# A change to a kernel

A Trainium2 kernel in raw Bass. Each change is traced through the code before it is run; then its result is given, and at the end why.

## The inputs

From the reference program:

~~~python
D_MODEL = 1024
BATCH = 1
SEQ = 256
DEPTH = 1
MEM_LEN = 256
EPS = 1e-6
HG_HEADS = 4
HG_FDIM = 128
HG_IDIM = 128
HG_WIDTH = HG_HEADS * HG_IDIM
GLA_HEADS = 4
GLA_KDIM = 64
GLA_VDIM = 128
GLA_WIDTH = GLA_HEADS * GLA_VDIM
GLA_GATE_RANK = 16
GLA_GATE_NORMALIZER = 16.0
MIX_WIDTH = HG_WIDTH + GLA_WIDTH
CHUNK = 64
IN_SPLITS = (HG_HEADS * HG_FDIM,
             HG_HEADS * HG_FDIM,
             HG_WIDTH,
             HG_WIDTH,
             GLA_HEADS * GLA_KDIM,
             GLA_HEADS * GLA_KDIM,
             GLA_WIDTH,
             GLA_WIDTH,
             GLA_GATE_RANK)
IN_WIDTH = sum(IN_SPLITS)
XA_HEADS = 4
XA_HDIM = D_MODEL // XA_HEADS
N_EXPERTS = 32
TOP_K = 4
D_EXPERT = D_MODEL
SWIGLU_LIMIT = 7.0
SWIGLU_ALPHA = 1.702
MOE_BLOCK = 256
kernel_name = "hybrid_hgrn2_gla_xattn_moe"
_drawn_inputs = setup_inputs
def setup_inputs(seed: int = 0) -> dict:
    key = jax.random.key(seed)
    ks = jax.random.split(key, 24)
    f32 = jnp.float32
    nrm = lambda k, shape, scale: jax.random.normal(k, shape, f32) * scale
    gain = lambda k, shape: 1.0 + 0.05 * jax.random.normal(k, shape, f32)
    L, D, E, F = DEPTH, D_MODEL, N_EXPERTS, D_EXPERT
    return {
        "x": nrm(ks[0], (BATCH, SEQ, D), 1.0),
        "mem": nrm(ks[1], (BATCH, MEM_LEN, D), 1.0),
        "norm_mix_w": gain(ks[2], (L, D)),
        "w_in": nrm(ks[3], (L, D, IN_WIDTH), D ** -0.5),
        "hg_lb_logits": nrm(ks[4], (L + 1, HG_HEADS * HG_FDIM), 0.1),
        "hg_onorm_w": gain(ks[5], (L, HG_IDIM)),
        "gla_w_gk2": nrm(ks[6], (L, GLA_GATE_RANK, GLA_HEADS * GLA_KDIM), GLA_GATE_RANK ** -0.5),
        "gla_b_gk": nrm(ks[7], (L, GLA_HEADS * GLA_KDIM), 0.1),
        "gla_onorm_w": gain(ks[8], (L, GLA_VDIM)),
        "w_out": nrm(ks[9], (L, MIX_WIDTH, D), MIX_WIDTH ** -0.5),
        "norm_xa_w": gain(ks[10], (L, D)),
        "norm_mem_w": gain(ks[11], (L, D)),
        "w_xq": nrm(ks[12], (L, D, D), D ** -0.5),
        "w_xkv": nrm(ks[13], (L, D, 2 * D), D ** -0.5),
        "w_xo": nrm(ks[14], (L, D, D), D ** -0.5),
        "norm_moe_w": gain(ks[15], (L, D)),
        "w_router": nrm(ks[16], (L, D, E), D ** -0.5),
        "b_router": nrm(ks[17], (L, E), 0.01),
        "w_gate_up": nrm(ks[18], (L, E, D, 2 * F), D ** -0.5),
        "b_gate_up": nrm(ks[19], (L, E, 2 * F), 0.01),
        "w_down": nrm(ks[20], (L, E, F, D), F ** -0.5),
        "b_down": nrm(ks[21], (L, E, D), 0.01),
        "norm_final_w": gain(ks[22], (D,)),
    }
def setup_inputs(seed=0):
    import zlib
    import numpy as np
    out = dict(_drawn_inputs(seed))
    spreads = {}
    factors = {'hg_lb_logits': 3.645,
     'norm_xa_w': 8.0,
     'b_gate_up': 8.0,
     'b_down': 8.0,
     'b_router': 3.085}
    for name, (base, spread) in spreads.items():
        noise = np.random.default_rng([zlib.crc32(name.encode()), seed]).standard_normal(out[name].shape)
        drawn = base * np.exp(spread * noise) if base else spread * noise
        out[name] = __import__('jax').numpy.asarray(drawn.astype(out[name].dtype))
    for name, factor in factors.items():
        out[name] = (out[name] * factor).astype(out[name].dtype)
    return out
~~~

## The kernel

This version passes the check below. Parts that the changes do not touch are left out, as marked.

~~~python
from contextlib import ExitStack
import numpy as np
# ... lines 3 to 8 stand in the diff
ACT = mybir.ActivationFunctionType
AX = mybir.AxisListType
P = 128
D = 1024
T = 256
NT = T // P
KT = D // P
EPS = 1e-6
CHUNK = 64
VD = 128
HEADS = 4
QT = 6
GKD = 64
# ... lines 22 to 25 left out
E = 32
TOPK = 4
LIMIT = 7.0
ALPHA = 1.702
ROWS = 64
MAXB = T // ROWS
CHUNKS = 12
GU_CHUNKS = KT
PW = 512
# ... lines 35 to 40 left out
def four(name):
    return [f"{name}{t}{h}" for t in range(2) for h in range(2)]
def level_jobs(s):
    return [f"lv{s}_h{t}" for t in range(NT if s < P else 1)] + [f"lv{s}_g{half}" for half in range(2)]
JOBS = (four("xT") + ["hf0", "hf1", "glr", "z"] + four("mT") + ["hq0", "hq1", "fT0", "fT1", "b0", "b1", "b2", "gq", "gk"]
        + ["hi0", "hi1"] + level_jobs(1) + ["gv0", "gv1"] + level_jobs(2) + ["hg0", "hg1"] + level_jobs(4)
# ... lines 47 to 60 stand in the diff
    with ctx:
        ctx.enter_context(nc.allow_non_contiguous_dma("small vectors are laid out by feature"))
        def sb(name, cols, dt=F32, rows=P):
            return ctx.enter_context(nc.sbuf_tensor(name, [rows, cols], dt))
        sem = {n: ctx.enter_context(nc.semaphore(n)) for n in SEMS}
        bank_full = [ctx.enter_context(nc.semaphore(f"bank_full{b}")) for b in range(8)]
        bank_taken = [ctx.enter_context(nc.semaphore(f"bank_taken{b}")) for b in range(8)]
        panel_in = [ctx.enter_context(nc.semaphore(f"panel_in{s}")) for s in range(SLOTS)]
        chunk_in = [ctx.enter_context(nc.semaphore(f"chunk_in{k}")) for k in range(CHUNKS)]
        banks = [ctx.enter_context(nc.psum_tensor(f"bank{b}", [P, 512], F32)) for b in range(8)]
        ring = sb("ring", CHUNKS * 2048)
        x_res_t = sb("x_res", NT * D)
        region1 = sb("region1", KT * T)
        region2 = sb("region2", KT * T)
        region3 = sb("region3", KT * T)
        region5 = sb("region5", NT * D)
        region6 = sb("region6", NT * D)
        region7 = sb("region7", 3 * QT * T)
        region10 = sb("region10", NT * D)
        r_t = sb("r_levels", 2 * QT * T)
        s_t = sb("s_matrices", 2 * HEADS * 3 * P)
        tmp_t = sb("tmp", 1024)
        row_t = sb("rows", 1024)
        ident = sb("ident", P)
# ... lines 85 to 89 left out
        cols = sb("norm_cols", 3 * KT)
        stat = sb("stat", 88)
        idx8 = sb("idx8", NT * 8, U32)
        table = sb("table", 3 * E + 1, I32, rows=1)
        def fm(t, off=0):
            return t[:, off:off + KT * T].rearrange("p (k t) -> p k t", t=T)
        def tm(t, off=0, n=D):
            return t[:, off:off + NT * n].rearrange("p (t n) -> p t n", n=n)
        small = region1
        x_res = tm(x_res_t)
        hT, yT, aT, oT = fm(region1), fm(region1), fm(region1), fm(region1)
        memT, qxT, h2T = fm(region2), fm(region2), fm(region2)
        f_tok = tm(region3, 0, 512)
# ... lines 103 to 115 stand in the diff
        bT = region7[:, 3072:4608].rearrange("p (k t) -> p k t", t=T)
# ... lines 117 to 134 stand in the diff
            return S[:, HEADS + half::2, :, :]
        g_tok = tm(s_t, 0, 768)
        e_f = tm(s_t, 1536, 512)
        l_z = tm(s_t, 2560, 256)
# ... lines 139 to 145 stand in the diff
        rstd = stat[:, 0:8]
        ssq = stat[:, 8:16]
        hsq = stat[:, 16:32].rearrange("p (t h) -> p t h", t=NT)
        hrms = stat[:, 64:80].rearrange("p (t h) -> p t h", t=NT)
        newton = stat[:, 80:88]
        dots = stat[:, 32:48].rearrange("p (t h) -> p t h", t=NT)
        nmax = stat[:, 48:56].rearrange("p (t h) -> p t h", t=NT)
        psums = stat[:, 56:64].rearrange("p (t h) -> p t h", t=NT)
        logits, chosen, gate_ex, gate_tok, rank_m = (small[:, c:c + NT * E].rearrange("p (t e) -> p t e", t=NT)
# ... lines 155 to 161 left out
        def chunk(k):
            return ring[:, k * 2048:(k + 1) * 2048]
# ... lines 164 to 168 left out
        def wait_taken(eng, job):
            n = JOBS.index(job)
            eng.wait_ge(bank_taken[n % 8], n // 8 + 1)
        def taken(ins, job):
            ins.then_inc(bank_taken[JOBS.index(job) % 8], 1)
        bank_y = [[banks[0], banks[1]], [banks[2], banks[3]]]
        bank_a, bank_g, bank_u, bank_d = banks[4], banks[5], banks[6], banks[7]
        block = ctx.enter_context(nc.Block())
        @block.sync
        def _(sp):
            for t in range(NT):
                sp.dma_start(x_res[:, t, :], A["x"][0, t * P:(t + 1) * P, :]).then_inc(sem["x_in"], 16)
            weight = {"w_in": A["w_in"], "w_xkv": A["w_xkv"], "w_out": A["w_out"], "w_xq": A["w_xq"], "w_xo": A["w_xo"]}
            for n, (name, c0, _) in enumerate(PANELS):
                if n >= SLOTS:
                    wait_full(sp, PANELS[n - SLOTS][2])
                src = weight[name][0, :, c0:c0 + PW].rearrange("(k p) n -> p k n", p=P)
                sp.dma_start(panel(n), src).then_inc(panel_in[n % SLOTS], 16)
                if n == 0:
                    sp.dma_start(mem_raw, A["mem"][0].rearrange("(t p) n -> p t n", p=P)).then_inc(sem["mem_in"], 16)
            def load_chunk(e, k):
                if k < GU_CHUNKS:
                    src = A["w_gate_up"][0, e, k * P:(k + 1) * P, :]
                    dst = chunk(k)
                else:
                    j = k - GU_CHUNKS
                    src = A["w_down"][0, e, 2 * j * P:(2 * j + 2) * P, :].rearrange("(a p) n -> p a n", p=P)
                    dst = chunk(k).rearrange("p (a n) -> p a n", a=2)
                sp.dma_start(dst, src).then_inc(chunk_in[k], 16)
# ... lines 198 to 201 left out
            wait_taken(sp, "table")
            with sp.Fori(1, E) as e:
                used = sp.value_load(table[0:1, bass.ds(e + 2 * E, 1)], min_val=0, max_val=CHUNKS * MAXB * E)
                for k in range(CHUNKS):
                    sp.wait_ge(sem["chunk_used"], used + (k + 1))
# ... lines 207 to 212 left out
        def _(pool):
            def by_feature(v):
                return v.rearrange("(k p) -> p k", p=P)
            pool.dma_start(w_mix, by_feature(A["norm_mix_w"][0])).then_inc(sem["w_mix_in"], 16)
            pool.dma_start(w_glr, A["w_in"][0, :, C_GLR:C_GLR + RANK].rearrange("(k p) n -> p k n", p=P)).then_inc(sem["glr_in"], 16)
            pool.dma_start(gk2, A["gla_w_gk2"][0]).then_inc(sem["glr_in"], 16)
            pool.dma_start(lb2, A["hg_lb_logits"].rearrange("(o a) n -> o a n", o=1).broadcast_to([P, 2, 512])).then_inc(sem["lb_in"], 16)
            pool.dma_start(gk_bias, A["gla_b_gk"].broadcast_to([P, 256])).then_inc(sem["gk_bias_in"], 16)
            steps = [0]
            def link(ins):
                steps[0] += 1
                ins.then_inc(sem["pool_step"], 1)
                pool.wait_ge(sem["pool_step"], steps[0])
# ... lines 226 to 229 left out
            link(pool.affine_select(out=tri[:, :], in_=ones[:, :], compare_op=ALU.is_ge, fill=0.0, base=0,
                                    pattern=[[1, P]], channel_multiplier=-1))
            link(pool.memset(tri[0:CHUNK, CHUNK:P], 0.0))
            link(pool.affine_select(out=strict[:, :], in_=ones[:, :], compare_op=ALU.is_gt, fill=0.0, base=0,
                                    pattern=[[1, P]], channel_multiplier=-1))
            pool.iota(iota[:, :], pattern=[[1, T]], base=0, channel_multiplier=0,
                      allow_small_or_imprecise_dtypes=True).then_inc(sem["consts_ready"], 1)
            pool.dma_start(w_mem, by_feature(A["norm_mem_w"][0])).then_inc(sem["vec_in"], 16)
            pool.dma_start(w_xa, by_feature(A["norm_xa_w"][0])).then_inc(sem["vec_in"], 16)
            pool.dma_start(onorm[:, 0:VD], A["hg_onorm_w"].broadcast_to([P, VD])).then_inc(sem["vec_in"], 16)
            pool.dma_start(onorm[:, VD:2 * VD], A["gla_onorm_w"].broadcast_to([P, VD])).then_inc(sem["vec_in"], 16)
            for n, s in enumerate(LEVELS[:-1]):
                m = masks[:, n, :].rearrange("p (b a r) -> p b a r", a=2, r=s)
                link(pool.memset(masks[:, n, :], 0.0))
                link(pool.memset(m[:, :, 1, :], 1.0))
                link(pool.affine_select(out=m[:, :, 1, :], in_=m[:, :, 1, :], compare_op=ALU.is_ge, fill=0.0, base=0,
                                        pattern=[[-2 * s, P // (2 * s)], [0, s]], channel_multiplier=1))
                pool.affine_select(out=m[:, :, 1, :], in_=m[:, :, 1, :], compare_op=ALU.is_gt, fill=0.0, base=s,
                                   pattern=[[2 * s, P // (2 * s)], [0, s]], channel_multiplier=-1).then_inc(sem["masks_ready"], 1)
            for job in ("b0", "b1", "b2"):
                wait_full(pool, job)
            pool.memset(s_t[:, :], 0.0).then_inc(sem["s_zeroed"], 1)
            wait_full(pool, "diag")
            pool.dma_start(w_router, A["w_router"][0].rearrange("(k p) n -> p k n", p=P)).then_inc(sem["router_in"], 16)
            pool.dma_start(b_router, A["b_router"].broadcast_to([P, E])).then_inc(sem["router_in"], 16)
            for job in level_jobs(64):
# ... lines 256 to 262 stand in the diff
            pool.dma_start(norm_row, A["norm_final_w"].rearrange("(o n) -> o n", o=1).broadcast_to([P, D])).then_inc(sem["final_row_in"], 16)
        @block.tensor
        def _(pe):
            done = [0]
            def begin(job):
                n = done[0]
                assert JOBS[n] == job, (JOBS[n], job)
                if n >= 8:
                    wait_taken(pe, JOBS[n - 8])
                return banks[n % 8]
            def end(ins):
                ins.then_inc(bank_full[done[0] % 8], 1)
                done[0] += 1
            def arrived(first_job_weight, c0):
                n = [p[:2] for p in PANELS].index((first_job_weight, c0))
                pe.wait_ge(panel_in[n % SLOTS], 16 * (n // SLOTS + 1))
                return panel(n)
            def transposes(prefix, src):
                for t in range(NT):
                    for h in range(2):
                        bk = begin(f"{prefix}{t}{h}")
                        for i in range(4):
                            k = 4 * h + i
                            last = pe.transpose(bk[:, i * P:(i + 1) * P], src[:, t, k * P:(k + 1) * P], ident[:, :])
                        end(last)
# ... lines 288 to 299 left out
            def level(n):
                pe.wait_ge(sem["r_ready"], n + 1)
                s = LEVELS[n]
                tiles = [(t, t) for t in range(NT)] if s < P else [(0, 1)]
# ... lines 304 to 310 left out
                for half in range(2):
                    bk = begin(f"lv{s}_g{half}")
                    for h in range(2):
                        rows = R[GKD * half:GKD * (half + 1), n % 2, HEADS + h, :]
# ... lines 315 to 428 left out
            for t in range(NT):
                for h in range(2):
# ... lines 431 to 436 left out
                    end(last)
            pe.wait_ge(sem["p_ready"], 4)
            for h in range(XH):
                bk = begin(f"pT{h}")
                for m in range(2):
                    for t in range(NT):
                        last = pe.transpose(bk[:, m * T + t * P:m * T + (t + 1) * P], probs[:, t, h, m * P:(m + 1) * P], ident[:, :])
                end(last)
            for job in ["xv00", "xv01", "xv10", "xv11"]:
                wait_taken(pe, job)
            for h in range(XH):
                wait_taken(pe, f"pT{h}")
                bk = begin(f"pv{h}")
# ... lines 450 to 452 left out
                        last = pe.matmul(bk[:, a * T:(a + 1) * T], (xv0, xv1)[h // 2][:, m, c:c + P], probsT[:, h, m, :],
                                         start=(m == 0), stop=(m == 1))
                end(last)
            for h in range(XH):
                wait_taken(pe, f"pv{h}")
            for i in range(2):
# ... lines 459 to 469 stand in the diff
                wait_taken(pe, job)
            pe.wait_ge(sem["router_in"], 32)
            bk = begin("router")
            for t in range(NT):
                for k in range(KT):
                    last = pe.matmul(bk[:, t * E:(t + 1) * E], h2T[:, k, t * P:(t + 1) * P], w_router[:, k, :],
                                     start=(k == 0), stop=(k == KT - 1))
            end(last)
            pe.wait_ge(sem["chosen_ready"], 1)
            bk = begin("rank")
            pe.matmul(bk[:, 0:E], strict[:, :], chosen[:, 0, :], start=True, stop=True)
            pe.matmul(bk[:, E:2 * E], ones[:, :], chosen[:, 0, :], start=True, stop=False)
            end(pe.matmul(bk[:, E:2 * E], strict[:, :], chosen[:, 1, :], start=False, stop=True))
            bk = begin("count")
            pe.matmul(bk[0:E, 0:1], chosen[:, 0, :], ones[:, 0:1], start=True, stop=False)
            end(pe.matmul(bk[0:E, 0:1], chosen[:, 1, :], ones[:, 0:1], start=False, stop=True))
            wait_taken(pe, "count")
            bk = begin("table")
            pe.matmul(bk[0:1, 0:E], nb_col, ident[0:E, 0:E], start=True, stop=True)
            end(pe.matmul(bk[0:1, E:2 * E], nb_col, strict[0:E, 0:E], start=True, stop=True))
            pe.wait_ge(sem["gates_ready"], 1)
            bk = begin("gT")
            for t in range(NT):
                last = pe.transpose(bk[0:E, t * P:(t + 1) * P], gate_tok[:, t, :], ident[:, :])
# ... lines 494 to 517 stand in the diff
                first = pe.value_load(table[0:1, bass.ds(e + E, 1)], min_val=0, max_val=MAXB * E)
                in_e = pe.snap(16 * e + 16)
                with pe.Fori(0, blocks) as c:
# ... lines 521 to 575 stand in the diff
                return nc.scalar.activation(out_, in_, func, **kw)
            def rows_squared(src, i, t, signal):
                fn(squares, src[:, t, :], ACT.Square, accum_out=ssq[:, i + t:i + t + 1]).then_inc(signal, 1)
                act.wait_ge(signal, t + 1)
            roots = [0]
            def root_guess(dst, mean):
                roots[0] += 1
                act.wait_ge(sem["mean_ready"], roots[0])
                fn(dst, mean, ACT.Ln).then_inc(sem["root_ln"], 1)
                act.wait_ge(sem["root_ln"], roots[0])
                fn(dst, dst, ACT.Exp, scale=-0.5).then_inc(sem["root_guess"], 1)
            def row_norm(i, t):
                root_guess(rstd[:, i + t:i + t + 1], ssq[:, i + t:i + t + 1])
            def take(job, dst, src=None, **kw):
                wait_full(act, job)
                src = bank_of(job)[:, :] if src is None else src
                taken(fn(dst, src, ACT.Copy, **kw), job)
            def tiles(job, n):
                return bank_of(job)[:, :].rearrange("p (k t) -> p k t", t=n)
# ... lines 595 to 605 left out
            fn(lb2[:, 0, :], lb2[:, 1, :], ACT.Exp).then_inc(sem["lb_exp"], 1)
# ... lines 607 to 611 left out
            fn(ez, ez, ACT.Exp).then_inc(sem["z_exp"], 1)
            act.wait_ge(sem["z_exp"], 1)
            fn(l_z, ez, ACT.Ln, bias=1.0).then_inc(sem["z_ln"], 1)
            for t in range(NT):
                act.wait_ge(sem["f_ready"], t + 1)
                fn(g_tok[:, t, 0:512], f_tok[:, t, :], ACT.Ln).then_inc(sem["lnf_ready"], 1)
            for i in range(2):
                wait_full(act, f"hq{i}")
                fn(tmp[:, i, :], bank_of(f"hq{i}")[:, :], ACT.Exp, scale=-1.0).then_inc(sem["hq_exp"], 1)
# ... lines 621 to 624 left out
            def decay(n):
                act.wait_ge(sem["r_diff"], n + 1)
                fn(R[:, n % 2], R[:, n % 2], ACT.Exp).then_inc(sem["r_exp"], 1)
            def gate_exp(name, i):
                for t in range(NT):
# ... lines 630 to 634 left out
                    fn(tmp[:, t, :], bank_of(f"{name}{t}")[:, :], ACT.Exp, scale=-1.0).then_inc(sem["gate_exp"], 1)
# ... lines 636 to 663 left out
            for t in range(NT):
                for h in range(2):
                    take(f"yT{t}{h}", yT[:, 4 * h:4 * h + 4, t * P:(t + 1) * P], tiles(f"yT{t}{h}", P))
# ... lines 667 to 672 left out
            take("xv11", xv1[:, 1, :])
            for j in range(4):
                take(f"xq{j}", qxT[:, 2 * j:2 * j + 2, :], tiles(f"xq{j}", T), scale=(D // XH) ** -0.5)
            for t in range(NT):
                for h in range(2):
                    job = f"sc{t}{h}"
                    act.wait_ge(sem["neg_max"], 2 * t + h + 1)
                    for i in range(2):
                        a = 2 * h + i
                        ins = fn(probs[:, t, a, :], bank_of(job)[:, i * T:(i + 1) * T], ACT.Exp,
                                 bias=nmax[:, t, a:a + 1], accum_out=psums[:, t, a:a + 1])
                    taken(ins, job)
            for h in range(XH):
                take(f"pT{h}", probsT[:, h], tiles(f"pT{h}", T))
            for h in range(XH):
                take(f"pv{h}", oT[:, 2 * h:2 * h + 2, :], tiles(f"pv{h}", T))
            for t in range(NT):
                for h in range(2):
                    wait_taken(act, f"xo{h}{t}")
# ... lines 692 to 698 stand in the diff
            for t in range(NT):
                act.wait_ge(sem["gate_max"], 1)
                fn(gate_ex[:, t, :], logits[:, t, :], ACT.Exp, bias=ngmax[:, t:t + 1]).then_inc(sem["gate_exps"], 1)
            take("gT", gT_sb, bank_of("gT")[0:E, 0:T])
            wait_taken(act, "table")
            with act.Fori(0, E) as e:
                blocks = act.value_load(table[0:1, bass.ds(e, 1)], min_val=1, max_val=MAXB)
                first = act.value_load(table[0:1, bass.ds(e + E, 1)], min_val=0, max_val=MAXB * E)
                with act.Fori(0, blocks) as c:
# ... lines 708 to 729 stand in the diff
            for t in range(NT):
                row_norm(0, t)
        @block.vector
        def _(dve):
            v = nc.vector
            steps = [0]
            def link(ins):
                steps[0] += 1
                ins.then_inc(sem["dve_step"], 1)
                dve.wait_ge(sem["dve_step"], steps[0])
            def tiles(job, n):
                return bank_of(job)[:, :].rearrange("p (k t) -> p k t", t=n)
            roots = [0]
            def inv_rms(dst, src, n):
                roots[0] += 1
                v.tensor_scalar(src, src, 1.0 / n, EPS, ALU.mult, ALU.add).then_inc(sem["mean_ready"], 1)
                dve.wait_ge(sem["root_guess"], roots[0])
                t = newton[:, 0:src.shape[1]]
                link(v.tensor_tensor(t, src, dst, ALU.mult))
                link(v.tensor_tensor(t, t, dst, ALU.mult))
                link(v.tensor_scalar(t, t, -0.5, 1.5, ALU.mult, ALU.add))
                link(v.tensor_tensor(dst, dst, t, ALU.mult))
            def normalise(src, i, squared, signal):
                for t in range(NT):
                    dve.wait_ge(squared, t + 1)
                    inv_rms(rstd[:, i + t:i + t + 1], ssq[:, i + t:i + t + 1], D)
                    v.tensor_scalar(xn[:, t, :], src[:, t, :], rstd[:, i + t:i + t + 1], None, ALU.mult).then_inc(signal, 1)
# ... lines 757 to 771 left out
            v.tensor_tensor(lb2[:, 1, :], lb2[:, 1, :], lb2[:, 0, :], ALU.subtract).then_inc(sem["lb_diff"], 1)
# ... lines 773 to 777 left out
            for t in range(NT):
                wait_taken(dve, f"hf{t}")
                link(over_one_plus(f_tok[:, t, :], lb2[:, 1, :], e_f[:, t, :]))
                v.tensor_tensor(f_tok[:, t, :], f_tok[:, t, :], lb2[:, 0, :], ALU.add).then_inc(sem["f_ready"], 1)
            dve.wait_ge(sem["gk_bias_in"], 16)
            wait_full(dve, "z")
            ins = v.tensor_tensor(zb, tiles("z", 256), gk_bias.unsqueeze(1).broadcast_to([P, NT, 256]), ALU.add)
            taken(ins, "z")
            wait_taken(dve, "z")
            v.scalar_tensor_tensor(ez, zb, -1.0, zb, ALU.mult, ALU.min).then_inc(sem["z_abs"], 1)
# ... lines 788 to 790 left out
            v.scalar_tensor_tensor(g_tok[:, :, 512:768], zb, 0.0, l_z, ALU.min, ALU.subtract).then_inc(sem["g_ready"], 1)
# ... lines 792 to 802 left out
            def differences(n):
# ... lines 804 to 808 left out
                if s < CHUNK:
# ... lines 810 to 813 left out
                    v.tensor_tensor(r2, b2, last, ALU.subtract).then_inc(sem["r_diff"], 1)
# ... lines 815 to 819 left out
                if s == CHUNK:
                    for c in (0, 2):
                        v.tensor_tensor(r[:, :, c, :], end_of(c), b[:, :, c, :], ALU.subtract)
                        ins = v.tensor_copy(r[:, :, c + 1, :], b[:, :, c + 1, :])
                else:
# ... lines 825 to 828 left out
                    ins = v.tensor_tensor(r[:, :, 0, :], r[:, :, 0, :], end_of(1), ALU.add)
                ins.then_inc(sem["r_diff"], 1)
            def decayed(n):
# ... lines 832 to 837 left out
                v.tensor_tensor(r2, r2, q2, ALU.mult).then_inc(sem["r_ready"], 1)
            def take_scores(n):
# ... lines 840 to 845 left out
                for half in range(2):
                    job = f"lv{s}_g{half}"
                    wait_full(dve, job)
                    src = bank_of(job)[:, :].rearrange("p (h t i) -> p h t i", h=2, t=NT)
                    taken(v.copy_predicated(S_gla(half)[:, :, 0:NT, :],
                                            mask.unsqueeze(1).unsqueeze(1).broadcast_to([P, 2, NT, P]), src), job)
            def gate(name, g):
                for t in range(NT):
# ... lines 854 to 859 left out
                    v.tensor_tensor(d4, d4, onorm[:, g * VD:(g + 1) * VD].unsqueeze(1).broadcast_to([P, HEADS, VD]),
                                    ALU.mult).then_inc(sem["gate_ready"], 1)
# ... lines 862 to 878 left out
            v.tensor_tensor(R[:, 0], qT, kT, ALU.mult).then_inc(sem["r_ready"], 1)
            wait_taken(dve, "diag")
            for t in range(NT):
                for g, group in enumerate("hg"):
                    job = f"o{t}{group}"
                    wait_full(dve, job)
                    for h in range(HEADS):
                        hh = g * HEADS + h
                        ins = v.scalar_tensor_tensor(o_tok[:, t, hh * VD:(hh + 1) * VD], v_tok[:, t, hh * VD:(hh + 1) * VD],
# ... lines 888 to 896 left out
                v.tensor_tensor(ot, ot, gates[:, t, :], ALU.mult).then_inc(sem["y_ready"], 1)
            def add_rows(prefix):
                for h in range(2):
                    for t in range(NT):
# ... lines 901 to 903 left out
                        taken(v.tensor_tensor(dst, dst, bank_of(job)[:, :], ALU.add), job)
# ... lines 905 to 907 left out
            for t in range(NT):
                for h in range(2):
                    wait_full(dve, f"sc{t}{h}")
                    v.tensor_reduce(nmax[:, t, 2 * h:2 * h + 2], tiles(f"sc{t}{h}", T), AX.X, ALU.max,
                                    negate=True).then_inc(sem["neg_max"], 1)
            for t in range(NT):
                for h in range(2):
                    wait_taken(dve, f"sc{t}{h}")
                    r = psums[:, t, 2 * h:2 * h + 2]
                    link(v.reciprocal(r, r))
                    p2 = probs[:, t, 2 * h:2 * h + 2, :]
                    v.tensor_tensor(p2, p2, r.unsqueeze(2).broadcast_to([P, 2, T]), ALU.mult).then_inc(sem["p_ready"], 1)
            add_rows("xo")
            dve.wait_ge(sem["moe_row_in"], 16)
            for t in range(NT):
                dve.wait_ge(sem["x2_squared"], t + 1)
# ... lines 924 to 929 stand in the diff
                                  b_router.unsqueeze(1).broadcast_to([P, NT, E]), ALU.add), "router")
            wait_taken(dve, "router")
            for t in range(NT):
                link(v.max(top8[:, t, :], logits[:, t, :]))
            v.tensor_scalar(ngmax, top8[:, :, 0], -1.0, None, ALU.mult).then_inc(sem["gate_max"], 1)
            for t in range(NT):
                link(v.max_index(idx8[:, t * 8:(t + 1) * 8], top8[:, t, :], logits[:, t, :]))
            link(v.tensor_copy(idxf, idx8[:, :].rearrange("p (t e) -> p t e", t=NT)))
            for r in range(TOPK):
                for t in range(NT):
                    if r == 0:
                        ins = v.tensor_scalar(chosen[:, t, :], iota[:, 0:E], idxf[:, t, r:r + 1], None, ALU.is_equal)
                    else:
                        ins = v.scalar_tensor_tensor(chosen[:, t, :], iota[:, 0:E], idxf[:, t, r:r + 1], chosen[:, t, :],
                                                     ALU.is_equal, ALU.add)
                    if (r, t) != (TOPK - 1, NT - 1):
# ... lines 946 to 953 stand in the diff
            link(v.reciprocal(gsum, gsum))
            v.tensor_tensor(gate_tok, gate_tok, gsum.unsqueeze(2).broadcast_to([P, NT, E]), ALU.mult).then_inc(sem["gates_ready"], 1)
            wait_full(dve, "count")
            count = bank_of("count")[0:E, 0:1]
            link(v.tensor_scalar(nb_col, count, float(ROWS), 1.0, ALU.is_gt, ALU.add))
            for m in range(2, MAXB):
                ins = v.scalar_tensor_tensor(nb_col, count, float(m * ROWS), nb_col, ALU.is_gt, ALU.add)
                if m < MAXB - 1:
                    link(ins)
            taken(ins, "count")
            wait_full(dve, "rank")
            ins = v.scalar_tensor_tensor(rank_m, bank_of("rank")[:, 0:NT * E].rearrange("p (t e) -> p t e", e=E), 1.0, chosen,
                                         ALU.add, ALU.mult)
            taken(ins, "rank")
            wait_taken(dve, "rank")
            link(v.tensor_scalar(rank_m, rank_m, -1.0, None, ALU.add))
            wait_full(dve, "table")
            rows = bank_of("table")[0:1, 0:2 * E]
            link(v.tensor_copy(table_f[0:1, 0:2 * E], rows))
            v.tensor_copy(table[0:1, 0:2 * E], table_f[0:1, 0:2 * E])
            link(v.tensor_scalar(table_f[0:1, 2 * E:3 * E], table_f[0:1, E:2 * E], float(CHUNKS), -float(CHUNKS), ALU.mult, ALU.add))
# ... lines 975 to 1014 stand in the diff
                    dst = x_res[:, t, h * 512:(h + 1) * 512]
                    v.tensor_tensor(dst, dst, bank_y[t][h][:, :], ALU.add).then_inc(sem["out_summed"], 1)
            dve.wait_ge(sem["final_row_in"], 16)
            for t in range(NT):
                dve.wait_ge(sem["out_squared"], t + 1)
                inv_rms(rstd[:, t:t + 1], ssq[:, t:t + 1], D)
                v.scalar_tensor_tensor(xn[:, t, :], x_res[:, t, :], rstd[:, t:t + 1], norm_row, ALU.mult,
                                       ALU.mult).then_inc(sem["out_ready"], 1)
_INS = ["x", "mem", "norm_mix_w", "w_in", "hg_lb_logits", "hg_onorm_w", "gla_w_gk2", "gla_b_gk", "gla_onorm_w", "w_out",
        "norm_xa_w", "norm_mem_w", "w_xq", "w_xkv", "w_xo", "norm_moe_w", "w_router", "b_router", "w_gate_up",
        "b_gate_up", "w_down", "b_down", "norm_final_w"]
def kernel(**inputs):
# ... lines 1027 to 1034 left out
    out = nc.dram_tensor("out_0", (1, T, D), F32, kind="ExternalOutput").ap()
# ... lines 1036 to 1038 left out
~~~

## The check

Each version is built for the chip and then run in the instruction-level simulator with its race detector on. The run must end, and the outputs must be finite and agree with the reference within bounds. A version can fail by a data race, a semaphore race, a deadlock, NaN or inf, wrong values, a read of memory that it has not written, or a refusal by the build. The simulator fills memory that was never written with NaN and refuses most reads of bytes that still belong to an earlier tile. The race detector takes semaphore waits and drains, with what follows from them, as order. Queue order serves between TensorE's matmuls and transposes, except in the row-tile case below; on another engine it does not order a compute instruction's write after an earlier compute instruction's read, whatever the distance. It also counts as data races, when nothing orders them, two engines on one PSUM bank and 32-partition quadrant, reads included; two matmuls from different row tiles of one tiling mode into one bank and quadrant; and two Pool instructions in which different Q7 cores both read or both write the same 16 partitions, the cores being counted from each operand's start partition. A wait on an engine's compute instruction covers its earlier compute instructions. Most reads of SBUF or PSUM bytes last written under another tensor's name are refused, padding included.

## Change 1, to the kernel above

~~~diff
--- before.py
+++ after.py
@@ -3,6 +3,7 @@
 import concourse.bass as bass
 from concourse import mybir
 F32 = mybir.dt.float32
+BF16 = mybir.dt.bfloat16
 I32 = mybir.dt.int32
 U32 = mybir.dt.uint32
 ALU = mybir.AluOpType
@@ -47,14 +48,14 @@
         + ["gg0", "gg1"] + level_jobs(8) + ["xk0", "xk1"] + level_jobs(16) + ["xk2", "xk3"] + level_jobs(32)
         + level_jobs(64) + ["xv00", "xv01"] + level_jobs(128) + ["diag", "o0h", "o0g", "o1h", "o1g", "xv10"]
         + four("yT") + four("out") + ["xv11"] + four("aT") + ["xq0", "xq1", "xq2", "xq3"] + four("sc")
-        + ["pT0", "pT1", "pT2", "pT3", "pv0", "pv1", "pv2", "pv3"] + four("xo") + ["bias"] + four("eT")
+        + ["pT0", "pT1", "pT2", "pT3", "pv0", "pv1", "pv2", "pv3"] + four("xo") + four("eT")
         + ["router", "rank", "count", "table", "gT"])
 SEMS = """x_in w_mix_in mem_in vec_in lb_in glr_in gk_bias_in router_in moe_row_in final_row_in bias_in
  consts_ready masks_ready s_zeroed x_squared x_normed mem_squared mem_normed lb_diff lb_exp f_ready lnf_ready
  z_abs z_exp z_ln g_ready hq_exp k_ready r_diff r_exp r_ready gate_exp gate_ready y_ready x1_squared x1_normed
  neg_max p_exp p_ready x2_squared h2_ready gate_max gate_exps chosen_ready nb_ready gates_ready up_gated mean_ready root_ln root_guess
- dve_step pool_step swiglu_step sel_ready xb_psum xb_ready yb0_psum yb0_ready comb_psum
- comb_ready yb1_psum yb1_ready gate_done g_clamped sig_ready act_ready selg_ready chunk_used yT_ready
+ dve_step pool_step sel_ready xb_psum xb_ready comb_psum comb_ready gate_done
+ g_clamped u_clamped sig_ready act_ready selg_ready chunk_used actT_psum actT_ready yb_ready
  scattered out_summed out_squared out_ready stored""".split()
 def build(nc, A, out):
     ctx = ExitStack()
@@ -103,13 +104,14 @@
         zb = tm(region3, 1024, 256)
         ez = tm(region3, 1536, 256)
         xkT = fm(region3)
-        b_gu_raw = region3[0:E, 0:2 * D]
+        b_gu = region3[:, 0:2 * D]
         mem_raw, v_tok = tm(region5), tm(region5)
         probs = region5[:, :].rearrange("p (t h m) -> p t h m", t=NT, h=XH)
         b_down_sb = region5[0:E, 0:D]
         lb2 = region6[:, 0:1024].rearrange("p (a n) -> p a n", a=2)
         squares = region6[:, 1024:2048]
         gates = tm(region6)
+        rest = tm(region6)
         probsT = region6[:, :].rearrange("p (h m t) -> p h m t", h=XH, m=2)
         qT = region7[:, 0:1536].rearrange("p (k t) -> p k t", t=T)
         kT = region7[:, 1536:3072].rearrange("p (k t) -> p k t", t=T)
@@ -117,18 +119,18 @@
         w_glr = region7[:, 3072:3200].rearrange("p (k n) -> p k n", n=RANK)
         gk2 = region7[0:RANK, 3200:3456]
         glrT = region7[0:RANK, 3456:3712]
-        sel = region7[:, 0:128].rearrange("p (t r) -> p t r", t=NT)[:, :, 0:ROWS]
-        selg = region7[:, 128:256].rearrange("p (t r) -> p t r", t=NT)[:, :, 0:ROWS]
-        xbT = region7[:, 256:256 + KT * ROWS].rearrange("p (k r) -> p k r", r=ROWS)
-        combT = region7[0:ROWS, 768:768 + T]
-        act_t, g_t, u_t, sg_t, yT_sb = (region7[:, c:c + KT * ROWS].rearrange("p (k r) -> p k r", r=ROWS)
-                                        for c in range(1024, 3584, 512))
-        yb = region7[0:ROWS, 3584:3584 + D]
+        sel = region7[:, 0:NT * ROWS // 2].bitcast(BF16).rearrange("p (t r) -> p t r", t=NT)
+        one_hot = region7[:, 64:64 + ROWS]
+        selg = region7[:, 128:384].rearrange("p (t r) -> p t r", t=NT)
+        combT = region7[:, 384:640]
+        xbT, actT = (region7[:, c:c + KT * ROWS].rearrange("p (k r) -> p k r", r=ROWS) for c in (640, 1152))
+        act_t, g_t, u_t, sg_t, yb = (region7[:, c:c + 512] for c in range(1664, 4224, 512))
         w_router = region7[:, 1024:1280].rearrange("p (k n) -> p k n", n=E)
         b_router = region7[:, 1280:1280 + E]
         gT_sb = region7[0:E, 1536:1536 + T]
         xn, h2 = tm(region10), tm(region10)
         R = r_t[:, :].rearrange("p (a k t) -> p a k t", a=2, t=T)
+        h2_parts = r_t[:, :].bitcast(BF16).rearrange("p (i t n) -> p i t n", i=3, t=NT)
         o_tok = r_t[:, 0:NT * D].rearrange("p (t n) -> p t n", n=D)
         S = s_t[:, :].rearrange("p (h a i) -> p h a i", h=2 * HEADS, a=3)
         def S_gla(half):
@@ -139,7 +141,6 @@
         xv0, xv1 = tm(tmp_t, 0, 512), tm(s_t, 0, 512)
         tmp = tmp_t[:, :].rearrange("p (a n) -> p a n", a=2)
         gk_bias = tmp_t[:, 0:256]
-        biasT = tmp_t[:, 0:E * 16].rearrange("p (e m) -> p e m", e=E)
         masks = row_t[:, 0:(len(LEVELS) - 1) * P].rearrange("p (l i) -> p l i", i=P)
         norm_row = row_t[:, :]
         w_mix, w_xa, w_mem = (cols[:, i * KT:(i + 1) * KT] for i in range(3))
@@ -256,7 +257,8 @@
                 wait_taken(pool, job)
             pool.dma_start(norm_row, A["norm_moe_w"].broadcast_to([P, D])).then_inc(sem["moe_row_in"], 16)
             wait_full(pool, "sc11")
-            pool.dma_start(b_gu_raw, A["b_gate_up"][0]).then_inc(sem["bias_in"], 16)
+            link(pool.memset(b_gu, 0.0))
+            pool.dma_start(b_gu[0:E, :], A["b_gate_up"][0]).then_inc(sem["bias_in"], 16)
             wait_full(pool, "pT3")
             pool.dma_start(b_down_sb, A["b_down"][0]).then_inc(sem["bias_in"], 16)
             pool.wait_ge(sem["h2_ready"], NT)
@@ -459,11 +461,6 @@
                 w = arrived("w_xo", i * PW)
                 by_token(f"xo{i}0", w, 0, oT)
                 by_token(f"xo{i}1", w, 1, oT)
-            pe.wait_ge(sem["bias_in"], 32)
-            bk = begin("bias")
-            for m in range(16):
-                last = pe.transpose(bk[:, m * E:(m + 1) * E], b_gu_raw[:, m * P:(m + 1) * P], ident[0:E, 0:E])
-            end(last)
             pe.wait_ge(sem["h2_ready"], NT)
             transposes("eT", h2)
             for job in four("eT"):
@@ -494,24 +491,22 @@
             end(last)
             for job in JOBS[-8:]:
                 wait_taken(pe, job)
+            pe.wait_ge(sem["bias_in"], 32)
             for t in range(NT):
                 for h in range(2):
                     pe.matmul(bank_y[t][h][:, :], gT_sb[:, t * P:(t + 1) * P], b_down_sb[:, h * 512:(h + 1) * 512],
                               start=True, stop=False, skip_group_check=True)
-            def transposed(out_, in_, mode=True):
-                return pe.matmul(out_, in_, ident[:, :], start=True, stop=True, is_transpose=mode, skip_group_check=True)
-            def rows_of_block(h, bk, mode=True):
-                for i in range(4):
-                    last = transposed(bk[0:ROWS, i * P:(i + 1) * P], yT_sb[:, 4 * h + i, :], mode)
+            def pair(bk, lhs, w, start, stop):
+                for half in range(2):
+                    last = pe.matmul(bk[half * ROWS:(half + 1) * ROWS, :], lhs, w[:, half * 512:(half + 1) * 512],
+                                     start=start, stop=stop, skip_group_check=True)
                 return last
-            def gates_of_block(bk, mode=True):
+            def scatter():
                 for t in range(NT):
-                    last = transposed(bk[0:ROWS, t * P:(t + 1) * P], selg[:, t, :], mode)
-                return last
-            def scatter(h):
-                for t in range(NT):
-                    last = pe.matmul(bank_y[t][h][:, :], combT[:, t * P:(t + 1) * P], yb[:, h * 512:(h + 1) * 512],
-                                     start=False, stop=False, skip_group_check=True)
+                    for half in range(2):
+                        rows = slice(half * ROWS, (half + 1) * ROWS)
+                        last = pe.matmul(bank_y[t][half][:, :], combT[rows, t * P:(t + 1) * P], yb[rows, :],
+                                         start=False, stop=False, skip_group_check=True)
                 return last
             with pe.Fori(0, E) as e:
                 blocks = pe.value_load(table[0:1, bass.ds(e, 1)], min_val=1, max_val=MAXB)
@@ -521,55 +516,45 @@
                     w1 = pe.snap(first + c + 1)
                     pe.wait_ge(sem["sel_ready"], w1)
                     for k in range(KT):
-                        if k == KT // 2:
-                            pe.wait_ge(sem["yT_ready"], w1)
-                        for t in range(NT):
-                            last = pe.matmul(bank_a[:, k * ROWS:(k + 1) * ROWS], h2[:, t, k * P:(k + 1) * P], sel[:, t, :],
-                                             start=(t == 0), stop=(t == NT - 1), skip_group_check=True)
+                        for i in range(3):
+                            for t in range(NT):
+                                last = pe.matmul(bank_a[:, k * ROWS:(k + 1) * ROWS], h2_parts[:, i, t, k * P:(k + 1) * P],
+                                                 sel[:, t, :], start=(i == 0 and t == 0), stop=(i == 2 and t == NT - 1),
+                                                 skip_group_check=True)
                     last.then_inc(sem["xb_psum"], 1)
-                    rows_of_block(0, bank_d).then_inc(sem["yb0_psum"], 1)
+                    for bk, c0 in ((bank_g, 0), (bank_u, D)):
+                        pair(bk, one_hot, b_gu[:, c0:c0 + D], True, False)
                     pe.wait_ge(sem["xb_ready"], w1)
                     for k in range(GU_CHUNKS):
                         pe.wait_ge(chunk_in[k], in_e)
-                        if k == 3:
-                            pe.wait_ge(sem["selg_ready"], w1)
-                            pe.wait_ge(sem["yb0_ready"], w1)
                         wk = chunk(k)
-                        for m in range(16):
-                            bk, i = (bank_g, m) if m < 8 else (bank_u, m - 8)
-                            last = pe.matmul(bk[:, i * ROWS:(i + 1) * ROWS], wk[:, m * P:(m + 1) * P], xbT[:, k, :],
-                                             start=(k == 0 and i == 0), stop=(k == KT - 1), skip_group_check=True)
-                            if k == KT - 1 and m == 7:
-                                last.then_inc(sem["gate_done"], 1)
-                        last.then_inc(sem["chunk_used"], 1)
-                        if k == 3:
-                            gates_of_block(bank_d).then_inc(sem["comb_psum"], 1)
-                    rows_of_block(1, bank_a).then_inc(sem["yb1_psum"], 1)
+                        last = pair(bank_g, xbT[:, k, :], wk[:, 0:D], False, k == KT - 1)
+                        if k == KT - 1:
+                            last.then_inc(sem["gate_done"], 1)
+                        pair(bank_u, xbT[:, k, :], wk[:, D:2 * D], False, k == KT - 1).then_inc(sem["chunk_used"], 1)
+                    pe.wait_ge(sem["yb_ready"], w1)
+                    scatter()
+                    pe.wait_ge(sem["selg_ready"], w1)
+                    for t in range(NT):
+                        last = pe.matmul(bank_d[:, t * P:(t + 1) * P], selg[:, t, :], ident[:, :], start=True, stop=True,
+                                         is_transpose=True, skip_group_check=True)
+                    last.then_inc(sem["comb_psum"], 1)
+                    pe.wait_ge(sem["act_ready"], w1)
+                    for i in range(4):
+                        last = pe.matmul(bank_a[:, i * P:(i + 1) * P], act_t[:, i * P:(i + 1) * P], ident[:, :], start=True,
+                                         stop=True, is_transpose=True, skip_group_check=True)
+                    last.then_inc(sem["actT_psum"], 1)
                     pe.wait_ge(sem["comb_ready"], w1)
-                    scatter(0)
-                    pe.wait_ge(sem["yb1_ready"], w1)
-                    scatter(1)
-                    pe.wait_ge(sem["act_ready"], w1)
+                    pe.wait_ge(sem["actT_ready"], w1)
                     for j in range(CHUNKS - GU_CHUNKS):
                         pe.wait_ge(chunk_in[GU_CHUNKS + j], in_e)
-                        wj = chunk(GU_CHUNKS + j)
                         for a in range(2):
                             f = 2 * j + a
-                            for m in range(KT):
-                                last = pe.matmul(bank_d[:, m * ROWS:(m + 1) * ROWS], wj[:, a * D + m * P:a * D + (m + 1) * P],
-                                                 act_t[:, f, :], start=(f == 0 and m == 0), stop=(f == KT - 1), skip_group_check=True)
+                            last = pair(bank_d, actT[:, f, :], chunk(GU_CHUNKS + j)[:, a * D:(a + 1) * D], f == 0, f == KT - 1)
                         last.then_inc(sem["chunk_used"], 1)
             total = pe.value_load(table[0:1, 3 * E:3 * E + 1], min_val=E, max_val=MAXB * E)
-            total1 = pe.snap(total + 1)
-            pe.wait_ge(sem["yT_ready"], total1)
-            rows_of_block(0, bank_a, False)
-            rows_of_block(1, bank_g, False).then_inc(sem["yb1_psum"], 1)
-            pe.wait_ge(sem["selg_ready"], total1)
-            gates_of_block(bank_d, False).then_inc(sem["comb_psum"], 1)
-            pe.wait_ge(sem["yb1_ready"], total1)
-            pe.wait_ge(sem["comb_ready"], total1)
-            scatter(0)
-            scatter(1).then_inc(sem["scattered"], 1)
+            pe.wait_ge(sem["yb_ready"], pe.snap(total + 1))
+            scatter().then_inc(sem["scattered"], 1)
         @block.scalar
         def _(act):
             def fn(out_, in_, func, **kw):
@@ -692,7 +677,6 @@
                 rows_squared(x_res, 6, t, sem["x2_squared"])
             for t in range(NT):
                 row_norm(6, t)
-            take("bias", biasT.rearrange("p e m -> p m e"), tiles("bias", E))
             for t in range(NT):
                 for h in range(2):
                     take(f"eT{t}{h}", h2T[:, 4 * h:4 * h + 4, t * P:(t + 1) * P], tiles(f"eT{t}{h}", P))
@@ -708,22 +692,15 @@
                     w1 = act.snap(first + c + 1)
                     act.wait_ge(sem["xb_psum"], w1)
                     fn(xbT, bank_a[:, :].rearrange("p (k r) -> p k r", r=ROWS), ACT.Copy).then_inc(sem["xb_ready"], 1)
-                    act.wait_ge(sem["yb0_psum"], w1)
-                    fn(yb[:, 0:512], bank_d[0:ROWS, :], ACT.Copy).then_inc(sem["yb0_ready"], 1)
-                    act.wait_ge(sem["comb_psum"], w1)
-                    fn(combT, bank_d[0:ROWS, 0:T], ACT.Copy).then_inc(sem["comb_ready"], 1)
-                    act.wait_ge(sem["yb1_psum"], w1)
-                    fn(yb[:, 512:1024], bank_a[0:ROWS, :], ACT.Copy).then_inc(sem["yb1_ready"], 1)
                     act.wait_ge(sem["g_clamped"], w1)
                     fn(sg_t, g_t, ACT.Sigmoid, scale=ALPHA).then_inc(sem["sig_ready"], 1)
+                    act.wait_ge(sem["comb_psum"], w1)
+                    fn(combT, bank_d[:, 0:T], ACT.Copy).then_inc(sem["comb_ready"], 1)
+                    act.wait_ge(sem["actT_psum"], w1)
+                    fn(actT.rearrange("p (h i) r -> p i h r", h=2), bank_a[:, :].rearrange("p (i h r) -> p i h r", h=2, r=ROWS),
+                       ACT.Copy).then_inc(sem["actT_ready"], 1)
                     act.wait_ge(sem["chunk_used"], act.snap(CHUNKS * w1))
-                    fn(yT_sb, bank_d[:, :].rearrange("p (k r) -> p k r", r=ROWS), ACT.Copy).then_inc(sem["yT_ready"], 1)
-            total1 = act.snap(act.value_load(table[0:1, 3 * E:3 * E + 1], min_val=E, max_val=MAXB * E) + 1)
-            act.wait_ge(sem["yb1_psum"], total1)
-            fn(yb[:, 0:512], bank_a[0:ROWS, :], ACT.Copy).then_inc(sem["yb0_ready"], 1)
-            fn(yb[:, 512:1024], bank_g[0:ROWS, :], ACT.Copy).then_inc(sem["yb1_ready"], 1)
-            act.wait_ge(sem["comb_psum"], total1)
-            fn(combT, bank_d[0:ROWS, 0:T], ACT.Copy).then_inc(sem["comb_ready"], 1)
+                    fn(yb, bank_d[:, :], ACT.Copy).then_inc(sem["yb_ready"], 1)
             for t in range(NT):
                 act.wait_ge(sem["out_summed"], 2 * t + 2)
                 rows_squared(x_res, 0, t, sem["out_squared"])
@@ -924,6 +901,13 @@
                 inv_rms(rstd[:, 6 + t:7 + t], ssq[:, 6 + t:7 + t], D)
                 v.scalar_tensor_tensor(h2[:, t, :], x_res[:, t, :], rstd[:, 6 + t:7 + t], norm_row, ALU.mult,
                                        ALU.mult).then_inc(sem["h2_ready"], 1)
+            def part(i, src):
+                link(v.tensor_copy(h2_parts[:, i], src))
+            part(0, h2)
+            link(v.tensor_tensor(rest, h2, h2_parts[:, 0], ALU.subtract))
+            part(1, rest)
+            link(v.tensor_tensor(rest, rest, h2_parts[:, 1], ALU.subtract))
+            part(2, rest)
             dve.wait_ge(sem["router_in"], 32)
             wait_full(dve, "router")
             taken(v.tensor_tensor(logits, bank_of("router")[:, 0:NT * E].rearrange("p (t e) -> p t e", e=E),
@@ -946,8 +930,8 @@
                         link(ins)
             ins.then_inc(sem["chosen_ready"], 1)
             dve.wait_ge(sem["chosen_ready"], 1)
-            v.memset(yT_sb, 0.0).then_inc(sem["yT_ready"], 1)
-            v.memset(selg, 0.0).then_inc(sem["selg_ready"], 1)
+            v.memset(combT, 0.0)
+            v.memset(yb, 0.0).then_inc(sem["yb_ready"], 1)
             dve.wait_ge(sem["gate_exps"], NT)
             link(v.tensor_tensor(gate_tok, gate_ex, chosen, ALU.mult))
             link(v.tensor_reduce(gsum, gate_tok, AX.X, ALU.add))
@@ -975,40 +959,30 @@
             v.tensor_scalar(table[0:1, 2 * E:3 * E], table_f[0:1, 2 * E:3 * E], 0.0, None, ALU.max)
             taken(v.tensor_tensor(table[0:1, 3 * E:3 * E + 1], table_f[0:1, E - 1:E], table_f[0:1, 2 * E - 1:2 * E], ALU.add), "table")
             wait_taken(dve, "table")
-            wait_taken(dve, "bias")
             with dve.Fori(0, E) as e:
                 blocks = dve.value_load(table[0:1, bass.ds(e, 1)], min_val=1, max_val=MAXB)
                 first = dve.value_load(table[0:1, bass.ds(e + E, 1)], min_val=0, max_val=MAXB * E)
                 with dve.Fori(0, blocks) as c:
-                    w0 = dve.snap(first + c)
                     w1 = dve.snap(first + c + 1)
                     rows = iota[:, bass.ds(c * ROWS, ROWS)]
+                    v.tensor_copy(one_hot, ident[:, bass.ds(e, 1)].broadcast_to([P, ROWS]))
                     for t in range(NT):
                         ins = v.tensor_scalar(sel[:, t, :], rows, rank_m[:, t, bass.ds(e, 1)], None, ALU.is_equal)
                     ins.then_inc(sem["sel_ready"], 1)
                     dve.wait_ge(sem["gate_done"], w1)
-                    v.tensor_tensor(g_t, bank_g[:, :].rearrange("p (k r) -> p k r", r=ROWS),
-                                    biasT[:, bass.ds(e, 1), 0:8].rearrange("p o m -> p (o m)").unsqueeze(2).broadcast_to([P, 8, ROWS]),
-                                    ALU.add).then_inc(sem["swiglu_step"], 1)
-                    base = dve.snap(w0 * 3)
-                    dve.wait_ge(sem["swiglu_step"], base + 1)
-                    v.tensor_scalar(g_t, g_t, LIMIT, None, ALU.min).then_inc(sem["g_clamped"], 1)
-                    dve.wait_ge(sem["chunk_used"], CHUNKS * w0 + GU_CHUNKS)
-                    v.tensor_tensor(u_t, bank_u[:, :].rearrange("p (k r) -> p k r", r=ROWS),
-                                    biasT[:, bass.ds(e, 1), 8:16].rearrange("p o m -> p (o m)").unsqueeze(2).broadcast_to([P, 8, ROWS]),
-                                    ALU.add).then_inc(sem["swiglu_step"], 1)
-                    dve.wait_ge(sem["swiglu_step"], base + 2)
-                    v.tensor_scalar(u_t, u_t, LIMIT, -LIMIT, ALU.min, ALU.max).then_inc(sem["swiglu_step"], 1)
-                    dve.wait_ge(sem["swiglu_step"], base + 3)
-                    dve.wait_ge(sem["g_clamped"], w1)
+                    v.tensor_scalar(g_t, bank_g[:, :], LIMIT, None, ALU.min).then_inc(sem["g_clamped"], 1)
+                    dve.wait_ge(sem["chunk_used"], dve.snap(CHUNKS * w1 - (CHUNKS - GU_CHUNKS)))
+                    v.tensor_scalar(u_t, bank_u[:, :], LIMIT, -LIMIT, ALU.min, ALU.max).then_inc(sem["u_clamped"], 1)
+                    for t in range(NT):
+                        for half in range(2):
+                            ins = v.tensor_scalar(selg[:, t, half * ROWS:(half + 1) * ROWS], rows, rank_m[:, t, bass.ds(e, 1)],
+                                                  gate_tok[:, t, bass.ds(e, 1)], ALU.is_equal, ALU.mult)
+                    ins.then_inc(sem["selg_ready"], 1)
+                    dve.wait_ge(sem["u_clamped"], w1)
                     v.scalar_tensor_tensor(u_t, u_t, 1.0, g_t, ALU.add, ALU.mult).then_inc(sem["up_gated"], 1)
                     dve.wait_ge(sem["up_gated"], w1)
                     dve.wait_ge(sem["sig_ready"], w1)
                     v.tensor_tensor(act_t, u_t, sg_t, ALU.mult).then_inc(sem["act_ready"], 1)
-                    for t in range(NT):
-                        ins = v.tensor_scalar(selg[:, t, :], rows, rank_m[:, t, bass.ds(e, 1)], gate_tok[:, t, bass.ds(e, 1)],
-                                              ALU.is_equal, ALU.mult)
-                    ins.then_inc(sem["selg_ready"], 1)
             dve.wait_ge(sem["scattered"], 1)
             for t in range(NT):
                 for h in range(2):
~~~

### Trace

1. Hunks in order.
- `BF16` added.
- `JOBS` loses "bias". `SEMS` loses `swiglu_step`, `yb0_*`, `yb1_*`, `yT_ready` and gains `u_clamped`, `actT_psum`, `actT_ready`, `yb_ready`.
- `b_gu` covers region3 on 128 partitions; `rest` is region6.
- region7 is laid out anew; `sel` becomes bf16; `h2_parts` is a bf16 view of `r_t`; `biasT` goes.
- Pool zeroes `b_gu`, then loads rows 0:32.
- PE drops the bias transposes and moves the `bias_in` wait. It gains `pair` and a two-row-tile `scatter`, and the loop over banks 4 to 7 is rewritten.
- ACT drops the bias take and the tail; it now copies `combT`, `actT`, `yb`.
- DVE splits `h2` into three bf16 parts, zeroes `combT` and `yb`, and builds `one_hot` and a doubled `selg`.

2. Space and legality. No tensor is added. region7 columns: `sel` 0:64 (128 bf16), `one_hot` 64:128, `selg` 128:384, `combT` 384:640, `xbT` 640:1152, `actT` 1152:1664, five tiles from 1664 to 4224, inside 4608. `r_t` is 3072 fp32 = 6144 bf16 = 3·2·1024. The gather has bf16 on both operands and an fp32 PSUM output. `pair` writes 512 columns from partition 0 or 64. In `scatter` both operands start at the same partition, 0 or 64. Each DVE op has at most one PSUM input. Pool touches only SBUF. The printed operands give no ground for a refusal.

3. Removed blocks. `begin` waits for job n−8 by index, so the shifted banks follow; every job after "xo" has a taker. `pe.wait_ge(sem["bias_in"], 32)` now stands before the first read of `b_down_sb` and of `b_gu`. `wait_taken(dve, "bias")` guarded only `biasT`. The waits on `JOBS[-8:]` still free all eight banks.

4. `b_gu`. Does the memset overtake the readers of `xkT` in region3? `wait_full(pool, "sc11")` precedes it. `link` orders it before the DMA. Rows 32:128 hold zeros, and `one_hot` picks row e. Closed by those two waits.

5. The split of `h2`. The lines run on without a gap:
`v.scalar_tensor_tensor(h2[:, t, :], ...).then_inc(sem["h2_ready"], 1)`, then `part(0, h2)`, which is `link(v.tensor_copy(h2_parts[:, 0], h2))`.
- Trip t=0: the write of `h2[:, 0, :]` is followed by the links of `inv_rms` for t=1. A wait on a DVE compute instruction covers earlier ones, so that half is ordered.
- Trip t=1: the write of `h2[:, 1, :]` raises `h2_ready` to 2. The next DVE instruction is the copy, which reads all 2048 columns of `h2`.
- Does DVE wait between them? `link` increments `dve_step` on the copy and waits after it. The printed waits on `h2_ready` belong to PE and Pool; DVE has none here.
- The Trainium skill, page "VectorE: DVE Perf Modes", states that the per-op drain does not make a same-engine read-after-write safe: a copy of a tile just written saw stale tail columns unless a semaphore or another op stood between. Here nothing stands between.
- The check grants queue order to TensorE. Elsewhere this kernel waits in this situation, as in `dve.wait_ge(sem["chosen_ready"], 1)`.
Finding: the write of `h2[:, 1, :]` and its read are unordered in the program itself, on every schedule.

6. The rest of the split. `rest` overwrites region6. `probsT` was last read by the pv matmuls, which precede the xo jobs that `add_rows("xo")` consumes (its wait lines are left out). `squares` was written by ACT, and `x2_squared` reached 2 before the split. `r_t` was last read as `o_tok`, far upstream through the bank chain. The four later steps are each linked. PE reads `h2_parts` after `sel_ready`, raised by a later DVE instruction. These hold.

7. Loop counts. Per block w1, `chunk_used` rises by 8 + 4 = 12. DVE waits for 12·w1 − 4: 8 at w1=1, 20 at w1=2, 188 at w1=16, each the last gate/up chunk. ACT waits for 12, 24, and so on. `yb_ready` is 1 after the memset and w1+1 after block w1. PE waits for w1 in the loop and total+1 at the end. Is there a cycle? ACT order is `xb_psum`, `g_clamped`, `comb_psum`, `actT_psum`, `chunk_used`. `selg_ready` is raised before DVE waits for `sig_ready`, and the sigmoid needs only `g_clamped`. Each wait has its producer upstream.

8. Banks across trips.
- `bank_a`: the gather of w1+1 follows PE's wait on `actT_ready` w1; the `act_t` transposes follow `xb_ready`.
- `bank_g`, `bank_u`: the bias pair of w1+1 follows `act_ready` w1, which comes after both clamps.
- `bank_d`: the `selg` transposes follow `yb_ready` w1; the down pair follows `comb_ready`.
- Do the two starts in `pair` clear each other? The Trainium skill, page "PSUM — Partial Sum Buffer", says a first matmul clears bits only on the quadrants that it writes. Partitions 0:64 and 64:128 are separate quadrants.
- The gather's groups for k = 0 to 7 each finish before the next start.
- `scatter`: row tile 0 writes banks 0 and 2, row tile 64 writes banks 1 and 3. The opening `gT_sb` matmuls use 32 rows, another tiling mode. Among these matmuls no bank is shared by two row tiles of one mode.

9. SBUF across trips.
- `one_hot` is written before `sel`, so `sel_ready` covers it; both rewrites follow `gate_done` of the previous block.
- `g_t` is rewritten after `sig_ready` and `up_gated`; its DVE read follows `u_clamped`, which covers the earlier clamp.
- `u_t` is rewritten after `gate_done` w1+1, downstream of `act_ready` w1.
- `combT` is rewritten after `comb_psum`, and `yb` after `chunk_used`; both increments come after `scatter`.
- First trip: `scatter` reads the zeros from the two memsets, under `yb_ready` 1.
- `gT_sb` (1536:1792) overlaps `actT` and `act_t`, whose first writes depend on loop matmuls issued after the `gT_sb` reads.

10. Values. `act_t[h*64+r, c]` is feature h·512+c. Transpose i puts feature h·512+i·128+p at column (h, r), and the copy stores it at k = 4h+i, matching down chunk f. The doubled `selg` gives `combT` the same gates on both halves. Three bf16 parts carry about 24 bits, and `sel` is 0 or 1. The arithmetic agrees with the earlier version.

11. Weighing. Steps 2 to 4 and 6 to 10 close. Step 5 does not: `part(0, h2)` reads `h2[:, 1, :]` directly after its write with no wait. It is met before the router and before any loop access. A build refusal of a new operand form would come earlier, but no printed line points to one. The forecast is a data race on `h2` in region10.

Verdict before the run: it fails with a data race (chance of passing: 10 in 100).

### Result

The version failed with a data race.

~~~text
RaceCondition: Single-core race (core 0)
READ(region10) without proper synchronization with prior op WRITE(region10) which is DVE instruction #219, but this READ is only synchronized with DVE instructions through #218.
Prior Instruction I-2170 : DVE TensorScalarPtr wait:S[dve_step]>=72 out=[dt.float32@region10_set+1024:[[2048, 128], [1, 1024]]] in=[dt.float32@x_res_set+1024:[[2048, 128], [1, 1024]], dt.float32@stat_set+7:[[88, 128], [1, 1]], dt.float32@rows_set:[[1024, 128], [1, 1024]]] op0=AluOpType.mult reverse0=False op1=AluOpType.mult reverse1=False apply_transpose=False is_tensor_scalar_addr=False is_scalar_tensor_tensor=True is_tensor_tensor_scan=False negate_second_output=False  update:S[h2_ready]++1
Current Instruction I-2171 : DVE TensorCopy out=[dt.bfloat16@r_levels_set:[[6144, 128], [1, 2048]]] in=[dt.float32@region10_set:[[2048, 128], [1, 2048]]]  update:S[dve_step]++1
~~~

## Trying a fix

Step 5 found this fault. I-2170, DVE instruction #219, writes `h2[:, 1, :]`, region10 columns 1024 to 2047; I-2171, `part(0, h2)`, reads all 2048 columns while ordered only through #218. A repair needs a DVE wait on `h2_ready`. Later splits use `link`.

~~~diff
--- before.py
+++ after.py
@@ -904,4 +904,5 @@
             def part(i, src):
                 link(v.tensor_copy(h2_parts[:, i], src))
+            dve.wait_ge(sem["h2_ready"], NT)
             part(0, h2)
             link(v.tensor_tensor(rest, h2, h2_parts[:, 0], ALU.subtract))
~~~

Both normalising writes raise `h2_ready`, so a wait for `NT`, which is 2, orders the whole of `h2` before the copy. Both producers stand earlier on DVE, so the wait adds no cycle, and no later step raises the count. The four remaining split steps are linked. What remains is a hidden fault in the new block loop or in an operand form; the bank, count and overlap checks in the trace close, so passing is likely. Chance of passing: 84 in 100.

The patched version passed the check.

The run confirms that the wait for `NT` orders the whole of `h2` before the copy, and no second fault showed; the patched version was not run on a chip. The patch cures the fault. The wait need not be on `h2_ready`, as the try says: a wait, before the copy, on a DVE compute instruction that stands after both writes would order them too. The copy reads what both writes wrote, so the wait orders no more than the copy needs, and the three-part split and the new block loop stay whole. The later split steps are already linked, and the printed lines show no other place to mend.

## Why change 1 failed

The deciding rule comes from the message and the check: a DVE read must be synchronized with an earlier DVE write that it depends on, and queue order does not count there.

Before the change, the readers of `h2` that the diff prints were on PE, behind `pe.wait_ge(sem["h2_ready"], NT)`. The DVE reader is new.

Hazards of this kind are real on a chip. The Trainium skill, page "VectorE: DVE Perf Modes", states that the drain does not make a same-engine read-after-write safe, and that a copy of a just-written tile's tail read stale columns. This copy reads both halves and was not run on a chip, so whether it would read stale columns there is not shown.

The trace in hindsight. Step 5 decided it and holds: it named the pair that the message reports. Step 6 rested on the left-out wait lines of `add_rows("xo")` for `rest` in region6, and on unprinted lines for the last readers of `r_t`. The patched version adds one wait and passes, so for the check it settles those, the open doubt about a build refusal in step 11, and steps 7 to 10.

To carry over. When a change adds a reader of what the same engine wrote earlier, on an engine other than TensorE, check that this engine itself has a wait or an explicit drain between the two. The wait may be on the write's own semaphore, for the count that the write brings it to, or on a later compute instruction of the engine, since that covers the earlier ones. Waits on other engines alone do not serve, unless this engine in turn waits for something that follows them. A `link` that waits after the new instruction protects its successors, not its own inputs.
